# Ordering the vector engine's reuse of scratch across the blocks of the S5 output-map construction

A Trainium2 kernel in raw Bass, reviewed for correctness before it was run.

## The reference

~~~python
import math
import jax, jax.numpy as jnp
from jax import lax
import numpy as np
D_MODEL = 1024
BATCH = 1
SEQ = 256
DEPTH = 2
N_EVEN = (DEPTH + 1) // 2
N_ODD = DEPTH // 2
RMS_EPS = 1e-6
SSM_GROUP = 16
SSM_GROUPS = D_MODEL // SSM_GROUP
SSM_STATE = 64
SSM_CHUNK = 128
DT_MIN = 1e-3
DT_MAX = 1e-1
MLA_HEADS = 16
MLA_NOPE = 64
MLA_ROPE = 32
MLA_V = 64
MLA_QK = MLA_NOPE + MLA_ROPE
MLA_Q_RANK = 384
MLA_KV_RANK = 256
ROPE_THETA = 10000.0
Q_BLOCK = 128
FFN_DIM = 2816
N_EXPERTS = 8
TOP_K = 2
EXPERT_DIM = 1792
kernel_name = 'hybrid_s5_mla_moe_sandwich_adaln'
def rms_norm(x, g):
    xf = x.astype(jnp.float32)
    y = xf * lax.rsqrt(jnp.mean(xf * xf, axis=-1, keepdims=True) + RMS_EPS)
    return (y * g.astype(jnp.float32)).astype(x.dtype)
def modulate(h, shift, scale):
    return h * (1 + scale[:, None, :]) + shift[:, None, :]
def cmul(ar, ai, br, bi):
    return ar * br - ai * bi, ar * bi + ai * br
def s5_mixer(u, a_re, a_im, log_dt, b_re, b_im, c_re, c_im, d, w_glu):
    bsz, seq, _ = u.shape
    f32 = jnp.float32
    a_re = a_re.astype(f32)
    a_im = a_im.astype(f32)
    dt = jnp.exp(log_dt.astype(f32))[:, None]
    mag = jnp.exp(a_re * dt)
    ab_re, ab_im = mag * jnp.cos(a_im * dt), mag * jnp.sin(a_im * dt)
    den = a_re * a_re + a_im * a_im
    num_re, num_im = ab_re - 1.0, ab_im
    f_re = (num_re * a_re + num_im * a_im) / den
    f_im = (num_im * a_re - num_re * a_im) / den
    bb_re, bb_im = cmul(f_re[..., None], f_im[..., None], b_re.astype(f32), b_im.astype(f32))
    c_re = c_re.astype(f32)
    c_im = c_im.astype(f32)
    n_chunks = seq // SSM_CHUNK
    uf = u.astype(f32)
    u_chunks = uf.reshape(bsz, n_chunks, SSM_CHUNK, SSM_GROUPS, SSM_GROUP).transpose(1, 2, 0, 3, 4)
    a_el_re = jnp.broadcast_to(ab_re, (SSM_CHUNK, 1, SSM_GROUPS, SSM_STATE))
    a_el_im = jnp.broadcast_to(ab_im, (SSM_CHUNK, 1, SSM_GROUPS, SSM_STATE))
    def combine(e1, e2):
        a1r, a1i, b1r, b1i = e1
        a2r, a2i, b2r, b2i = e2
        ar, ai = cmul(a2r, a2i, a1r, a1i)
        br, bi = cmul(a2r, a2i, b1r, b1i)
        return ar, ai, br + b2r, bi + b2i
    def chunk_step(carry, u_c):
        h0r, h0i = carry
        bu_re = jnp.einsum('tbgh,gph->tbgp', u_c, bb_re)
        bu_im = jnp.einsum('tbgh,gph->tbgp', u_c, bb_im)
        acr, aci, hr, hi = lax.associative_scan(combine, (a_el_re, a_el_im, bu_re, bu_im), axis=0)
        pr, pi = cmul(acr, aci, h0r[None], h0i[None])
        hr = hr + pr
        hi = hi + pi
        y = jnp.einsum('tbgp,ghp->tbgh', hr, c_re) - jnp.einsum('tbgp,ghp->tbgh', hi, c_im)
        return (hr[-1], hi[-1]), y
    h_init = (jnp.zeros((bsz, SSM_GROUPS, SSM_STATE), f32), jnp.zeros((bsz, SSM_GROUPS, SSM_STATE), f32))
    _, ys = lax.scan(chunk_step, h_init, u_chunks)
    y = ys.transpose(2, 0, 1, 3, 4).reshape(bsz, seq, D_MODEL)
    y = (y + d.astype(f32) * uf).astype(u.dtype)
    z = jax.nn.gelu(y)
    gl = z @ w_glu
    return gl[..., :D_MODEL] * jax.nn.sigmoid(gl[..., D_MODEL:])
def rope(x, cos, sin):
    half = MLA_ROPE // 2
    xf = x.astype(jnp.float32)
    x1, x2 = xf[..., :half], xf[..., half:]
    return jnp.concatenate([x1 * cos - x2 * sin, x1 * sin + x2 * cos], axis=-1).astype(x.dtype)
def mla_mixer(h, positions, w_in, q_norm, kv_norm, w_uq, w_ukv, w_o):
    bsz, seq, _ = h.shape
    proj = h @ w_in
    cq = rms_norm(proj[..., :MLA_Q_RANK], q_norm)
    ckv = rms_norm(proj[..., MLA_Q_RANK:MLA_Q_RANK + MLA_KV_RANK], kv_norm)
    k_rope_in = proj[..., MLA_Q_RANK + MLA_KV_RANK:]
    q = (cq @ w_uq).reshape(bsz, seq, MLA_HEADS, MLA_QK)
    kv = (ckv @ w_ukv).reshape(bsz, seq, MLA_HEADS, MLA_NOPE + MLA_V)
    k_nope, v = kv[..., :MLA_NOPE], kv[..., MLA_NOPE:]
    half = MLA_ROPE // 2
    inv_freq = ROPE_THETA ** (-jnp.arange(half, dtype=jnp.float32) / half)
    ang = positions.astype(jnp.float32)[..., None, None] * inv_freq
    cos, sin = jnp.cos(ang), jnp.sin(ang)
    q = jnp.concatenate([q[..., :MLA_NOPE], rope(q[..., MLA_NOPE:], cos, sin)], axis=-1)
    k_rope = rope(k_rope_in[:, :, None, :], cos, sin)
    k = jnp.concatenate([k_nope, jnp.broadcast_to(k_rope, (bsz, seq, MLA_HEADS, MLA_ROPE))], axis=-1)
    n_blocks = seq // Q_BLOCK
    q_blocks = q.reshape(bsz, n_blocks, Q_BLOCK, MLA_HEADS, MLA_QK).transpose(1, 0, 2, 3, 4)
    key_idx = jnp.arange(seq)
    sm_scale = MLA_QK ** -0.5
    def attend(args):
        q_blk, blk = args
        q_idx = blk * Q_BLOCK + jnp.arange(Q_BLOCK)
        s = jnp.einsum('bqhd,bkhd->bhqk', q_blk, k, preferred_element_type=jnp.float32) * sm_scale
        s = jnp.where(key_idx[None, :] <= q_idx[:, None], s, -jnp.inf)
        p = jax.nn.softmax(s, axis=-1).astype(v.dtype)
        return jnp.einsum('bhqk,bkhd->bqhd', p, v)
    o = lax.map(attend, (q_blocks, jnp.arange(n_blocks)))
    o = o.transpose(1, 0, 2, 3, 4).reshape(bsz, seq, MLA_HEADS * MLA_V)
    return o @ w_o
def dense_swiglu(h, w_in, w_out):
    gu = h @ w_in
    return (jax.nn.silu(gu[..., :FFN_DIM]) * gu[..., FFN_DIM:]) @ w_out
def moe_swiglu(h, w_router, b_router, w_in, w_out):
    bsz, seq, d = h.shape
    t = h.reshape(-1, d)
    logits = (t @ w_router).astype(jnp.float32) + b_router.astype(jnp.float32)
    top_val, top_idx = lax.top_k(logits, TOP_K)
    top_w = jax.nn.softmax(top_val, axis=-1)
    comb = jnp.sum(jax.nn.one_hot(top_idx, N_EXPERTS, dtype=jnp.float32) * top_w[..., None], axis=1)
    out = jnp.zeros_like(t)
    for e in range(N_EXPERTS):
        gu = t @ w_in[e]
        y_e = (jax.nn.silu(gu[:, :EXPERT_DIM]) * gu[:, EXPERT_DIM:]) @ w_out[e]
        out = out + comb[:, e:e + 1].astype(t.dtype) * y_e
    return out.reshape(bsz, seq, d)
def setup_inputs(seed: int = 0) -> dict:
    key = jax.random.key(seed)
    ks = iter(jax.random.split(key, 32))
    f32 = jnp.float32
    def nrm(shape, scale):
        return jax.random.normal(next(ks), shape, f32) * scale
    x = nrm((BATCH, SEQ, D_MODEL), 1.0)
    c = nrm((BATCH, D_MODEL), 1.0)
    offset = jax.random.randint(next(ks), (BATCH, 1), 0, 4096, dtype=jnp.int32)
    positions = offset + jnp.arange(SEQ, dtype=jnp.int32)[None, :]
    norm_g = 1.0 + nrm((DEPTH, 4, D_MODEL), 0.01)
    w_ada = nrm((DEPTH, D_MODEL, 6 * D_MODEL), 0.5 * D_MODEL ** -0.5)
    b_ada = nrm((DEPTH, 6 * D_MODEL), 0.02)
    n_idx = jnp.arange(SSM_STATE, dtype=f32)
    ssm_a_re = -0.5 + nrm((N_EVEN, SSM_GROUPS, SSM_STATE), 0.01)
    ssm_a_im = math.pi * n_idx + nrm((N_EVEN, SSM_GROUPS, SSM_STATE), 0.01)
    ssm_log_dt = jax.random.uniform(next(ks), (N_EVEN, SSM_GROUPS), f32, math.log(DT_MIN), math.log(DT_MAX))
    ssm_b_re = nrm((N_EVEN, SSM_GROUPS, SSM_STATE, SSM_GROUP), (2 * SSM_GROUP) ** -0.5)
    ssm_b_im = nrm((N_EVEN, SSM_GROUPS, SSM_STATE, SSM_GROUP), (2 * SSM_GROUP) ** -0.5)
    ssm_c_re = nrm((N_EVEN, SSM_GROUPS, SSM_GROUP, SSM_STATE), (2 * SSM_STATE) ** -0.5)
    ssm_c_im = nrm((N_EVEN, SSM_GROUPS, SSM_GROUP, SSM_STATE), (2 * SSM_STATE) ** -0.5)
    ssm_d = nrm((N_EVEN, D_MODEL), 1.0)
    ssm_w_glu = nrm((N_EVEN, D_MODEL, 2 * D_MODEL), D_MODEL ** -0.5)
    ffn_w_in = nrm((N_EVEN, D_MODEL, 2 * FFN_DIM), D_MODEL ** -0.5)
    ffn_w_out = nrm((N_EVEN, FFN_DIM, D_MODEL), FFN_DIM ** -0.5)
    mla_w_in = nrm((N_ODD, D_MODEL, MLA_Q_RANK + MLA_KV_RANK + MLA_ROPE), D_MODEL ** -0.5)
    mla_q_norm = 1.0 + nrm((N_ODD, MLA_Q_RANK), 0.01)
    mla_kv_norm = 1.0 + nrm((N_ODD, MLA_KV_RANK), 0.01)
    mla_w_uq = nrm((N_ODD, MLA_Q_RANK, MLA_HEADS * MLA_QK), MLA_Q_RANK ** -0.5)
    mla_w_ukv = nrm((N_ODD, MLA_KV_RANK, MLA_HEADS * (MLA_NOPE + MLA_V)), MLA_KV_RANK ** -0.5)
    mla_w_o = nrm((N_ODD, MLA_HEADS * MLA_V, D_MODEL), (MLA_HEADS * MLA_V) ** -0.5)
    moe_w_router = nrm((N_ODD, D_MODEL, N_EXPERTS), D_MODEL ** -0.5)
    moe_b_router = nrm((N_ODD, N_EXPERTS), 0.01)
    moe_w_in = nrm((N_ODD, N_EXPERTS, D_MODEL, 2 * EXPERT_DIM), D_MODEL ** -0.5)
    moe_w_out = nrm((N_ODD, N_EXPERTS, EXPERT_DIM, D_MODEL), EXPERT_DIM ** -0.5)
    return {'x': x, 'c': c, 'positions': positions, 'norm_g': norm_g, 'w_ada': w_ada, 'b_ada': b_ada,
            'ssm_a_re': ssm_a_re, 'ssm_a_im': ssm_a_im, 'ssm_log_dt': ssm_log_dt,
            'ssm_b_re': ssm_b_re, 'ssm_b_im': ssm_b_im, 'ssm_c_re': ssm_c_re, 'ssm_c_im': ssm_c_im,
            'ssm_d': ssm_d, 'ssm_w_glu': ssm_w_glu, 'ffn_w_in': ffn_w_in, 'ffn_w_out': ffn_w_out,
            'mla_w_in': mla_w_in, 'mla_q_norm': mla_q_norm, 'mla_kv_norm': mla_kv_norm,
            'mla_w_uq': mla_w_uq, 'mla_w_ukv': mla_w_ukv, 'mla_w_o': mla_w_o,
            'moe_w_router': moe_w_router, 'moe_b_router': moe_b_router,
            'moe_w_in': moe_w_in, 'moe_w_out': moe_w_out}
def reference(x, c, positions, norm_g, w_ada, b_ada,
              ssm_a_re, ssm_a_im, ssm_log_dt, ssm_b_re, ssm_b_im, ssm_c_re, ssm_c_im,
              ssm_d, ssm_w_glu, ffn_w_in, ffn_w_out,
              mla_w_in, mla_q_norm, mla_kv_norm, mla_w_uq, mla_w_ukv, mla_w_o,
              moe_w_router, moe_b_router, moe_w_in, moe_w_out):
    c_act = jax.nn.silu(c)
    for i in range(DEPTH):
        j = i // 2
        mod = c_act @ w_ada[i] + b_ada[i]
        sh1, sc1, g1 = mod[:, :D_MODEL], mod[:, D_MODEL:2 * D_MODEL], mod[:, 2 * D_MODEL:3 * D_MODEL]
        sh2, sc2, g2 = mod[:, 3 * D_MODEL:4 * D_MODEL], mod[:, 4 * D_MODEL:5 * D_MODEL], mod[:, 5 * D_MODEL:]
        h = modulate(rms_norm(x, norm_g[i, 0]), sh1, sc1)
        if i % 2 == 0:
            h = s5_mixer(h, ssm_a_re[j], ssm_a_im[j], ssm_log_dt[j], ssm_b_re[j], ssm_b_im[j],
                         ssm_c_re[j], ssm_c_im[j], ssm_d[j], ssm_w_glu[j])
        else:
            h = mla_mixer(h, positions, mla_w_in[j], mla_q_norm[j], mla_kv_norm[j],
                          mla_w_uq[j], mla_w_ukv[j], mla_w_o[j])
        x = x + g1[:, None, :] * rms_norm(h, norm_g[i, 1])
        h = modulate(rms_norm(x, norm_g[i, 2]), sh2, sc2)
        if i % 2 == 0:
            h = dense_swiglu(h, ffn_w_in[j], ffn_w_out[j])
        else:
            h = moe_swiglu(h, moe_w_router[j], moe_b_router[j], moe_w_in[j], moe_w_out[j])
        x = x + g2[:, None, :] * rms_norm(h, norm_g[i, 3])
    return x
_drawn_inputs = setup_inputs
def setup_inputs(seed=0):
    import zlib
    import numpy as np
    out = dict(_drawn_inputs(seed))
    spreads = {}
    factors = {'norm_g': 3.461,
     'ssm_a_re': 8.0,
     'ssm_b_re': 2.941,
     'ssm_b_im': 3.047,
     'ssm_c_re': 4.09,
     'ssm_c_im': 3.07,
     'mla_q_norm': 8.0,
     'mla_kv_norm': 8.0,
     'moe_b_router': 12.352}
    for name, (base, spread) in spreads.items():
        noise = np.random.default_rng([zlib.crc32(name.encode()), seed]).standard_normal(out[name].shape)
        drawn = base * np.exp(spread * noise) if base else spread * noise
        out[name] = __import__('jax').numpy.asarray(drawn.astype(out[name].dtype))
    for name, factor in factors.items():
        out[name] = (out[name] * factor).astype(out[name].dtype)
    return out
~~~

## The kernel before

This version failed with a data race:

~~~text
RaceCondition: Single-core race (core 0)
WRITE(s5_rtmp_62) without proper synchronization with prior op READ(s5_rtmp_62) which is DVE instruction #194, but this WRITE is only synchronized with DVE instructions through #193.
Prior Instruction I-9545 : DVE TensorTensor wait:S[dve_chain]>=70 out=[dt.float32@s5_out_map_58_set+16:[[9216, 128], [144, 8], [1, 64]]] in=[dt.float32@s5_out_map_58_set+16:[[9216, 128], [144, 8], [1, 64]], dt.float32@s5_rtmp_62_set:[[1024, 128], [1, 512]]] op=AluOpType.subtract  update:S[o_low]++1
Current Instruction I-9549 : DVE TensorTensor out=[dt.float32@s5_rtmp_62_set:[[1024, 128], [1, 512]]] in=[dt.float32@c_t_77_set+640:[[1024, 128], [16, 8], [0, 4], [1, 16]], dt.float32@a_pow_78_set+361:[[576, 128], [9, 8], [1, 4], [0, 16]]] op=AluOpType.mult 
~~~

Parts that the change does not touch are left out, as marked.

~~~python
import math
from contextlib import ExitStack
import numpy as np
import concourse.bass as bass
from concourse import mybir
F32, F32R, I32, U32 = mybir.dt.float32, mybir.dt.float32r, mybir.dt.int32, mybir.dt.uint32
ALU, ACT, AX = mybir.AluOpType, mybir.ActivationFunctionType, mybir.AxisListType
P = 128
D = 1024
DT = D // P
SEQ = 256
TT = SEQ // P
EPS = 1e-6
NG, GH, NS, L = 64, 16, 64, 8
NJ = SEQ // L
GI = NG // 2
Y_ORDER = (0, 1, 4, 5, 2, 3, 6, 7)
FFN, NE, ED, FB = 2816, 8, 1792, 256
FSTEPS, MSTEPS = FFN // FB, ED // FB
H, NOPE, ROPE, VD = 16, 64, 32, 64
QK = NOPE + ROPE
QR, KR = 384, 256
PROJ = QR + KR + ROPE
HALF = ROPE // 2
SCALE = QK ** -0.5
NEG = -1e30
RING = 6
EARLY = 6
UNIT = 2048
NSEC = 12
GATES = (2, 5, 8, 11)
# ... lines 32 to 35 left out
ROUND = float(1.5 * 2 ** 23)
PI_SAFE = 3.1415925
# ... lines 38 to 54 left out
STREAM = raw_stream()
V_GLU = 0
V_FFN = 8
V_MLA = V_FFN + 3 * FSTEPS
V_MOE = V_MLA + 12
V_ALL = V_MOE + 3 * MSTEPS * NE
RAW_OF_ADA = {n: r for r, (k, n) in enumerate(STREAM) if k == "ada"}
RAW_OF_W = {n: r for r, (k, n) in enumerate(STREAM) if k == "w"}
# ... lines 63 to 73 left out
def program(nc, x_in, c_in, pos_in, norm_g, w_ada, b_ada, a_re, a_im, log_dt, b_re, b_im, c_re, c_im, d_in,
# ... lines 75 to 77 left out
    with ctx:
        KB = 1024
        BASE = 16512
        def at(name, shape, kb, dtype=F32):
            return nc.alloc_sbuf_tensor_at(name, shape, dtype, offset=BASE + int(kb * KB))
        def sem(name):
            return ctx.enter_context(nc.semaphore(name))
        def scratch(name, shape):
            return nc.dram_tensor(name, shape, F32, kind="Internal").ap()
        RAW = at("raw", [P, RING, UNIT], 0)
        HI = at("w_hi", [P, RING, UNIT], 48, F32R)
        LO = at("w_lo", [P, RING, UNIT], 96, F32R)
        RTC = [at("s5_in_map_re", [P, GI, P], 48), at("s5_in_map_im", [P, GI, P], 96)]
        G = at("s5_g", [P, 2, GI, NJ], 56)
        M = at("s5_chunk_map", [P, 2, 4, L, 8, GH], 64)
        S = at("s5_state", [P, 2, GI, NJ], 104)
        TD = at("s5_low_turned", [P, 2, 8, 2, 4 * GH], 104)
        O = at("s5_out_map", [P, 2, GI, L + 1, GH], 112)
        TAB = at("s5_phase", [P, 2, GI, NJ], 148)
        XN0 = at("xn0", [P, TT, D], 156)
        U = at("s5_u", [P, NG, NJ], 156)
        RTMP = at("s5_rtmp", [P, 2, 512], 164)
        R8T = at("s5_r8", [P, GI, NJ], 168)
        TMP = at("s5_tmp", [P, GI, NJ], 172)
        STRIPS = [at("s5_strip_a", [P, L, 8, GH], 180), at("s5_strip_b", [P, L, 8, GH], 176)]
        RBLKS = [at("s5_rblk_a", [P, 2, 4, L, GH], 180), at("s5_rblk_b", [P, 2, 4, L, GH], 143)]
        BB = at("s5_bb", [P, 2, GI, GH], 184)
        UT = at("u_t", [P, DT, L, NJ], 188)
        SHIFT = at("s5_shift", [P, 2, 3 * GH], 179)
        TURN = at("s5_turns", [P, 3, 8, GI], 112)
        YR = at("s5_y", [P, DT, L, NJ], 148)
        YT = at("y_t", [P, DT, SEQ], 56)
        BN = at("b_nat", [P, 2, GI, GH], 116)
        CN = at("c_nat", [P, 2, 4, 2, NS], 120)
        CT = at("c_t", [P, 2, GI, GH], 172)
        PW = at("a_pow", [P, 2, GI, L + 1], 176)
        PWR = at("a_pow_rev", [P, 2, GI, L], 132.5)
        SM = at("s5_small", [P, 36, GI], 134.5)
        ROWS = at("param_rows", [96, P], 139)
        AROWS = at("a_rows", [96, 2, NS], 139.5)
        LDT = at("ldt_rows", [96, 2], 140)
        AT = at("a_t", [P, 96], 140.5)
        X = at("x", [P, TT, D], 144)
        TOK = at("tok", [P, TT, D], 152)
        AH = at("act_hi", [P, DT, SEQ], 160, F32R)
        AL = at("act_lo", [P, DT, SEQ], 168, F32R)
        H32 = at("act_f32", [P, DT, SEQ], 176)
        JUNK = at("junk", [P, 2, D], 176)
        JUNK0 = at("junk0", [P, 2, D], 188)
        RES = at("res_tmp", [P, TT, D], 176)
        SQ = at("squares", [P, D], 188)
        PSQ = at("proj_squares", [P, 4, 512], 176)
        SG = at("glu_sig", [P, 2, TT, FB], 184)
        GTH = at("gt_hi", [P, 4, SEQ], 184, F32R)
        GTL = at("gt_lo", [P, 4, SEQ], 188, F32R)
        FS = at("ffn_silu", [P, 4, SEQ], 176)
        FP = at("ffn_prod", [P, 4, SEQ], 180)
        GROW = at("gate_row", [P, D], 192)
        WIDE = at("ada_wide", [P, 2, 256], 196)
        MROW = at("mod_rows", [4, 2, 256], 198)
        BROW = at("bias_rows", [4, 2, 256], 200)
        NROW = at("norm_rows", [4, 2, 256], 202)
        Q = at("q_tok", [P, TT, H, QK], 144)
        PR = at("mla_proj", [P, TT, PROJ], 152)
        CQH = at("cq_hi", [P, 5, SEQ], 160, F32R)
        CQL = at("cq_lo", [P, 5, SEQ], 165, F32R)
        KF = at("k_tok", [P, TT, H, QK], 176)
        VV = at("v_tok", [P, TT, H, VD], 188)
        OTH = at("o_hi", [P, DT, SEQ], 160, F32R)
        OTL = at("o_lo", [P, DT, SEQ], 168, F32R)
        QKT = at("qk_t", [QK, 2, 2, SEQ], 156)
        PB = at("probs", [P, 3, 384], 196)
        PTB = at("probs_t", [P, 2, 384], 200.5)
        RTM = at("rope_tmp", [P, 4, H, HALF], 199)
        C32 = at("cq_f32", [P, 5, SEQ], 176)
        ROT = at("rope_ang", [P, 8, TT, HALF], 196)
        XEH = at("xe_hi", [P, 2, DT, P], 160, F32R)
        XEL = at("xe_lo", [P, 2, DT, P], 168, F32R)
        ONE = at("one_hot", [P, 2, TT, P], 176)
        HOT = at("hot_cols", [P, 2, 2, TT], 178)
        YACC = at("y_acc", [P, TT, D], 184)
        YH = at("y_e_hi", [P, D], 192, F32R)
        YL = at("y_e_lo", [P, D], 179, F32R)
        XE32 = at("xe_f32", [P, DT, P], 192)
        EGH = at("e_hi", [P, 2, 2, P], 196, F32R)
        EGL = at("e_lo", [P, 2, 2, P], 198, F32R)
        ESI = at("e_silu", [P, 2, FB], 200)
        EPR = at("e_prod", [P, 2, FB], 202)
        TRI = at("tri", [P, P], 196)
        ONES = at("ones", [P, P], 196.5)
        WR = at("w_router_sb", [P, DT, NE], 197)
        BRT = at("b_router_sb", [P, NE], 198.5)
        VG = at("v_gate_up", [P, 2, DT, 2, FB], 0)
        VDN = at("v_down", [P, 2, 2, D], 32)
        VX = at("v_x", [P, DT, P], 160)
        VY = at("v_y", [P, D], 164)
        VT = at("v_prod_t", [P, 2, 2, P], 168)
        VC = at("v_cols", [P, 2, TT], 170)
        VH = at("v_one_hot", [P, 2, TT, P], 176)
        kc = 204
        IDENT = at("ident", [P, P], kc)
        VEC = at("vec_t", [P, 88], kc + .5)
        MOD = at("mod_t", [P, NSEC, DT], kc + .875)
        CS = at("rope_cs", [P, 2, TT, HALF], kc + 1.25)
        ST = at("stats", [P, 32], kc + 1.5)
        CB = at("c_bcast", [P, DT, 32], kc + 1.625)
        MASK = at("mask", [P, SEQ], kc + 1.625)
        PT = at("one_hot_t", [P, SEQ], kc + 1.625)
        PTR = at("one_hot_tr", [P, SEQ], kc + 1.625, F32R)
        IOTA = at("iota", [P, P], kc + 2.625)
        IOTI = nc.alloc_sbuf_tensor_at("iota_i", [P, P], I32, offset=BASE + int(142 * KB))
        PS = ctx.enter_context(nc.psum_tensor("ps", [P, 8, 512], F32))
        LG = at("logits", [P, TT, NE], 200)
        M8 = at("top8", [P, TT, 8], 200.125)
        I8 = nc.alloc_sbuf_tensor_at("top8_idx", [P, TT, 8], U32, offset=BASE + int(200.25 * KB))
        IF = at("top_idx_f", [P, TT, 2], 200.375)
        WT = at("top_w", [P, 4, TT], 200.5)
        SEL = at("sel", [P, 2, TT, NE], 200.625)
        COMB = at("comb", [P, TT, NE], 200.875)
        MSK = at("chosen", [P, TT, NE], 201)
        SLOT = at("slot_of", [P, TT, NE], kc + 3.125)
        COMBP = at("comb_keep", [P, TT, NE], kc + 3.125 + 0.0625)
        POSI = nc.alloc_sbuf_tensor_at("pos_i", [P, TT], I32, offset=BASE + int((kc + 3.125 + 0.125) * KB))
        POSF = at("pos_f", [P, TT], kc + 3.125 + .15625)
        EPSC = at("eps_c", [P, 1], kc + 3.125 + .1875)
        WSL = at("slot_w", [P, 1], kc + 3.125 + .28125)
        CNT = nc.alloc_sbuf_tensor_at("expert_counts", [P, 16], I32, offset=BASE + int((kc + 3.125 + .3125) * KB))
        INVF = at("inv_freq", [P, HALF], kc + 3.125 + .21875)
# ... lines 206 to 220 left out
        dt_ok, tre_ok, ang_ok, fun_ok, bb_ok, shift_ok = sems("dt_ok tre_ok ang_ok fun_ok bb_ok shift_ok")
        o_low, o_turn, o_zero = sems("o_low o_turn o_zero")
        rblk_ok, rt_ps, rt_ok, o_ok, strip_ps, strip_ok, m_zero, tab_ok = sems(
            "rblk_ok rt_ps rt_ok o_ok strip_ps strip_ok m_zero tab_ok")
# ... lines 225 to 957 left out
        def _(act):
# ... lines 959 to 1063 left out
            for j in range(4):
                act.wait_ge(o_low, 2 * j + 2)
                if j >= 2:
                    act.wait_ge(o_ok, j - 1)
# ... lines 1068 to 1249 left out
                        weighted_rows(e - 1, 1 - j, first and j == 1, False)
                    if not (first and tau == 0):
                        products_hi(i, tau - 1, first)
                    if up_next:
                        split_moe(i, nb)
                    split_moe(i, moe_units(first, last_pair, tau)[2])
                    act.wait_ge(unit_used, moe_at(i, moe_units(first, last_pair, tau)[1]) + 1)
                    if not (first and tau < 2):
                        act.wait_ge(e_prod, i * (2 * MSTEPS) + tau - 1)
                    af(ESI[:, tau % 2, :], PS[:, 4 + tau % 2, 0:FB], ACT.Silu).then_inc(e_silu, 1)
                    if s == 0 and not start:
                        slot_rows(e - 1, first and j == 1)
                    if s >= 5 and not end:
                        gather_columns(e + 1, 1 - j, s - 5, first=start)
            split_to(V_MOE + EARLY - 1)
            gather_columns(0, 0, 0, first=True)
            split_to(V_MOE + EARLY)
            gather_columns(0, 0, 1, bank=6)
            most = most_crowded(act)
            moe_loop(act, expert_pair)
            slot_rows(NE - 1, False)
            products_hi(NE // 2 - 1, 2 * MSTEPS - 1, False)
            weighted_rows(NE - 1, 1, False, True)
            def second_pass(e, k):
                for s in range(MSTEPS):
                    act.wait_ge(v_gu, k * MSTEPS + s + 1)
                    af(ESI[:, s % 2, :], PS[:, 4 + s % 2, 0:FB], ACT.Silu).then_inc(v_silu, 1)
                act.wait_ge(v_used, k * MSTEPS + MSTEPS)
                af(VY[:, :], PS[:, 0:2, :].rearrange("p a n -> p (a n)"), cp).then_inc(v_y, 1)
                act.wait_ge(v_acc, k + 1)
            second_passes(act, most, second_pass)
            sqrt_ahead(4)
            residual_stats(3, [YACC[:, tt, :] for tt in range(TT)], tok, [(acc_ok, 4 * NE - 2), (acc_ok, 4 * NE)])
            for tt in range(TT):
                act.wait_ge(res_ok, 3 * TT + tt + 1)
                act.dma_start(out[0, tt * P:(tt + 1) * P, :], X[:, tt, :]).then_inc(out_done, 16)
            act.wait_ge(out_done, 16 * TT)
            act.wait_ge(x_out, 16)
            for g in gate_out:
                act.wait_ge(g, 16)
        @block.vector
        def _(dve):
            chain = [0]
            v_ = nc.vector
            def link_(ins):
                link(dve, dch, chain, ins)
            tt_, ts_, stt = v_.tensor_tensor, v_.tensor_scalar, v_.scalar_tensor_tensor
            done = [0]
            def split_to(v_end):
                while done[0] < v_end:
                    v = done[0]
                    slot, w = v % RING, unit_width(v)
                    dve.wait_ge(hi_done, v + 1)
                    tt_(LO[:, slot, 0:w], RAW[:, RAW_OF_W[v] % RING, 0:w], HI[:, slot, 0:w].bitcast(F32), ALU.subtract)\
                        .then_inc(lo_done, 1)
                    done[0] += 1
            def cmul(out, x, y, t):
                tt_(out[0], x[0], y[0], ALU.mult)
                tt_(t[0], x[1], y[1], ALU.mult)
                tt_(out[1], x[0], y[1], ALU.mult)
                link_(tt_(t[1], x[1], y[0], ALU.mult))
                tt_(out[0], out[0], t[0], ALU.subtract)
                ins = tt_(out[1], out[1], t[1], ALU.add)
                return ins
            def reduce_angle(r, x, k, quarter):
                link_(ts_(k, x, INV_2PI, quarter, ALU.mult, ALU.add))
                link_(ts_(k, k, ROUND, None, ALU.add))
                link_(ts_(k, k, -ROUND, None, ALU.add))
                link_(stt(out=r, in0=k, scalar=-TWO_PI_1, in1=x, op0=ALU.mult, op1=ALU.add))
                link_(stt(out=r, in0=k, scalar=-TWO_PI_2, in1=r, op0=ALU.mult, op1=ALU.add))
                link_(stt(out=r, in0=k, scalar=-TWO_PI_3, in1=r, op0=ALU.mult, op1=ALU.add))
                if quarter:
                    link_(ts_(r, r, math.pi / 2, None, ALU.add))
                return ts_(r, r, PI_SAFE, -PI_SAFE, ALU.min, ALU.max)
            def sm(i, n=1):
                return SM[:, i, :] if n == 1 else SM[:, i:i + n, :]
            dve.wait_ge(a_in, 48)
            v_.tensor_copy(AROWS[64:96, :, :], LDT[64:96, :].unsqueeze(2).broadcast_to([32, 2, NS])).then_inc(ldt_ok, 1)
            dve.wait_ge(vec_ps, 1)
            v_.tensor_copy(VEC[:, 0:85], PS[:, 2, 0:85]).then_inc(vec_ok, 1)
            dve.wait_ge(at_ps, 1)
            v_.tensor_copy(AT[:, :], PS[:, 3, 0:96]).then_inc(at_ok, 1)
            dve.wait_ge(at_ok, 1)
            are, aim = AT[:, 0:32], AT[:, 32:64]
            tt_(sm(24), are, are, ALU.mult)
            link_(tt_(sm(25), aim, aim, ALU.mult))
            link_(tt_(sm(24), sm(24), sm(25), ALU.add))
            v_.reciprocal(sm(24), sm(24))
            dve.wait_ge(dt_ok, 1)
            tt_(sm(1), are, sm(0), ALU.mult).then_inc(tre_ok, 1)
            link_(tt_(sm(2), aim, sm(0), ALU.mult))
            for i, f in enumerate((1.0, 0.5, float(L), 1.0, float(L))):
                last = ts_(sm(8 + i), sm(2), f, None, ALU.mult)
            link_(last)
            link_(reduce_angle(sm(3, 3), sm(8, 3), sm(26, 3), 0.0))
            reduce_angle(sm(6, 2), sm(11, 2), sm(26, 2), 0.25).then_inc(ang_ok, 1)
            for k in range(4):
                last = ts_(TURN[:, 0, k, :], sm(2), float(2 * L << k), None, ALU.mult)
            link_(last)
            link_(reduce_angle(TURN[:, 1, 0:4, :], TURN[:, 0, 0:4, :], TURN[:, 2, 0:4, :], 0.0))
            reduce_angle(TURN[:, 1, 4:8, :], TURN[:, 0, 0:4, :], TURN[:, 2, 0:4, :], 0.25).then_inc(ang_ok, 1)
            dve.wait_ge(cact_ok, 1)
            v_.tensor_copy(CB[:, :, :], ST[:, 24:32].unsqueeze(2).broadcast_to([P, DT, 32])).then_inc(cb_ok, 1)
            dve.wait_ge(fun_ok, 2)
            ar, ai = PW[:, 0, :, 1], PW[:, 1, :, 1]
            v_.memset(PW[:, 0, :, 0], 1.0)
            v_.memset(PW[:, 1, :, 0], 0.0)
            tt_(ar, sm(18), sm(16), ALU.mult)
            tt_(ai, sm(18), sm(13), ALU.mult)
            link_(ts_(sm(25), sm(18), 1.0, None, ALU.add))
            tt_(sm(25), sm(19), sm(25), ALU.mult)
            link_(tt_(sm(26), sm(14), sm(14), ALU.mult))
            link_(tt_(sm(25), sm(25), sm(16), ALU.mult))
            link_(stt(out=sm(25), in0=sm(26), scalar=-2.0, in1=sm(25), op0=ALU.mult, op1=ALU.add))
            tt_(sm(27), sm(25), are, ALU.mult)
            tt_(sm(28), ai, aim, ALU.mult)
            tt_(sm(29), ai, are, ALU.mult)
            link_(tt_(sm(30), sm(25), aim, ALU.mult))
            tt_(sm(27), sm(27), sm(28), ALU.add)
            link_(tt_(sm(29), sm(29), sm(30), ALU.subtract))
            tt_(sm(31), sm(27), sm(24), ALU.mult)
            link_(tt_(sm(32), sm(29), sm(24), ALU.mult))
            def pw(t0, t1):
                return [PW[:, c, :, t0:t1] for c in range(2)]
            def tmp(n):
                return [RTMP[:, i, 0:GI * n].rearrange("p (g n) -> p g n", g=GI) for i in range(2)]
            link_(cmul(pw(2, 3), pw(1, 2), pw(1, 2), tmp(1)))
            for m in (2, 4):
                y = [a.broadcast_to([P, GI, m]) for a in pw(m, m + 1)]
                link_(cmul(pw(m + 1, 2 * m + 1), pw(1, m + 1), y, tmp(m)))
            for t in range(L):
                last = v_.tensor_copy(PWR[:, :, :, t], PW[:, 0:2, :, L - 1 - t])
            ts_(PW[:, 0, :, 8], PW[:, 1, :, 4], -1.0, None, ALU.mult)
            link_(last)
            tb = [RTMP[:, i, :].rearrange("p (g h) -> p g h", g=GI) for i in range(2)]
            dve.wait_ge(bn_in, 64)
            fb = [sm(31 + i).unsqueeze(2).broadcast_to([P, GI, GH]) for i in range(2)]
            cmul([BB[:, c, :, :] for c in range(2)], fb, [BN[:, c, :, :] for c in range(2)], tb).then_inc(bb_ok, 1)
            dve.wait_ge(bb_ok, 1)
            def r_block(r):
                g = slice(4 * r, 4 * r + 4)
                if r:
                    dve.wait_ge(rblk_ok, 2 * r)
                if r >= 2:
                    dve.wait_ge(rt_ps, 2 * r - 2)
                sh = [P, 4, L, GH]
                p = [PWR[:, c, g, :].unsqueeze(3).broadcast_to(sh) for c in range(2)]
                b = [BB[:, c, g, :].unsqueeze(2).broadcast_to(sh) for c in range(2)]
                o = [RBLKS[r % 2][:, c, :, :, :] for c in range(2)]
                t = [RTMP[:, i, :].rearrange("p (g t h) -> p g t h", g=4, t=L) for i in range(2)]
                tt_(o[0], p[0], b[0], ALU.mult)
                tt_(t[0], p[1], b[1], ALU.mult)
                tt_(o[1], p[0], b[1], ALU.mult)
                link_(tt_(t[1], p[1], b[0], ALU.mult))
                tt_(o[0], o[0], t[0], ALU.subtract).then_inc(rblk_ok, 1)
                tt_(o[1], o[1], t[1], ALU.add).then_inc(rblk_ok, 1)
            def mod_rows(s):
                dve.wait_ge(row_in[s % 2], 16 * (s // 2 + 1))
                dve.wait_ge(bias_in[s % 2], 32 * (s // 2 + 1))
                rows = MROW[:, s % 2, :]
                if s in GATES:
                    link_(tt_(rows, rows, BROW[:, s % 2, :], ALU.add))
                    tt_(rows, rows, NROW[:, s % 2, :], ALU.mult).then_inc(mrow_ok, 1)
                else:
                    tt_(rows, rows, BROW[:, s % 2, :], ALU.add).then_inc(mrow_ok, 1)
            def mod_columns(s):
                bank = (4 if s < 6 else 6) + s % 2
                n = sum(1 for i in range(s + 1) if i not in GATES)
                dve.wait_ge(mod_ps, n)
                src = PS[:, bank, 256:256 + DT]
                l, kind = divmod(s, 6)
                if kind in (1, 4):
                    w = VEC[:, (4 * l + (0 if kind == 1 else 2)) * DT:(4 * l + (0 if kind == 1 else 2) + 1) * DT]
                    stt(out=MOD[:, s, :], in0=src, scalar=1.0, in1=w, op0=ALU.add, op1=ALU.mult).then_inc(mod_ok, 1)
                else:
                    v_.tensor_copy(MOD[:, s, :], src).then_inc(mod_ok, 1)
            def norm_rows(m, src, dst):
                for tt in range(TT):
                    dve.wait_ge(n_rt, TT * m + tt + 1)
                    link_(v_.reciprocal(ST[:, 8 + tt:9 + tt], ST[:, 6 + tt:7 + tt]))
                    ts_(dst[:, tt, :], src[:, tt, :], ST[:, 8 + tt:9 + tt], None, ALU.mult).then_inc(n_tok, 1)
            def columns(m, dt):
                s = 6 * (m // 2) + 3 * (m % 2)
                return MOD[:, s + 1, dt:dt + 1], MOD[:, s, dt:dt + 1]
            def norm_columns(m, split=True):
                dve.wait_ge(mod_ok, 2 * (m + 1))
                for dt in range(DT):
                    dve.wait_ge(n_ps, 4 * m + dt // 2 + 1)
                    a, b = columns(m, dt)
                    ts_(H32[:, dt, :], PS[:, (0, 0, 4, 0)[m] + dt // 2, (dt % 2) * SEQ:(dt % 2 + 1) * SEQ], a, b, ALU.mult, ALU.add)\
                        .then_inc(n_f32, 1)
                    if split and dt >= 2:
                        norm_lo(m, dt - 2)
                if split:
                    norm_lo(m, DT - 2)
                    norm_lo(m, DT - 1)
            def norm_lo(m, dt):
                dve.wait_ge(n_hi, DT * (m - 1) + dt + 1)
                tt_(AL[:, dt, :], H32[:, dt, :], AH[:, dt, :].bitcast(F32), ALU.subtract).then_inc(n_lo, 1)
            def o_base(j):
                lags, sh, g = slice(1, 5), [P, 8, 4, GH], slice(8 * j, 8 * j + 8)
                cr, ci = [CT[:, c, g, :].unsqueeze(2).broadcast_to(sh) for c in range(2)]
                pr, pi = [PW[:, c, g, lags].unsqueeze(3).broadcast_to(sh) for c in range(2)]
                dst = [O[:, c, g, lags, :] for c in range(2)]
                t0, t1 = [RTMP[:, c, :].rearrange("p (g t h) -> p g t h", g=8, t=4) for c in range(2)]
                tt_(dst[0], cr, pr, ALU.mult)
                tt_(dst[1], ci, pr, ALU.mult)
                tt_(t0, ci, pi, ALU.mult)
                link_(tt_(t1, cr, pi, ALU.mult))
                tt_(dst[0], dst[0], t0, ALU.subtract).then_inc(o_low, 1)
                stt(out=dst[1], in0=dst[1], scalar=-1.0, in1=t1, op0=ALU.mult, op1=ALU.subtract).then_inc(o_low, 1)
            def o_high(j):
                dve.wait_ge(o_turn, j + 1)
                dve.wait_ge(o_low, 2 * j + 2)
                for k in range(8):
                    gi = 8 * j + k
                    last = stt(out=O[:, :, gi, 5:9, :].rearrange("p c t h -> p c (t h)"),
                               in0=O[:, :, gi, 1:5, :].rearrange("p c t h -> p c (t h)"), scalar=PW[:, 0, gi, 4:5],
                               in1=TD[:, j % 2, k, :, :], op0=ALU.mult, op1=ALU.add)
                last.then_inc(o_ok, 1)
            r_block(0)
            norm_rows(0, XN0, XN0)
            for r in range(1, 6):
                r_block(r)
            mod_rows(0)
            mod_rows(1)
            mod_columns(0)
            mod_columns(1)
            for r in range(6, 8):
                r_block(r)
            dve.wait_ge(rblk_ok, 16)
            v_.memset(TAB[:, 0, :, 0:1], 1.0)
            link_(v_.memset(TAB[:, 1, :, 0:1], 0.0))
            dve.wait_ge(fun_ok, 3)
            for k in range(5):
                m = 1 << k
                z = [TURN[:, 0, 3 + k, :], TURN[:, 0, k - 1, :]] if k else [sm(17), sm(15)]
                y = [a.unsqueeze(2).broadcast_to([P, GI, m]) for a in z]
                link_(cmul([TAB[:, c, :, m:2 * m] for c in range(2)], [TAB[:, c, :, 0:m] for c in range(2)], y, tmp(m)))
            v_.memset(R8T[:, :, 0:1], 0.0)
            v_.tensor_copy(R8T[:, :, 1:], sm(20).unsqueeze(2).broadcast_to([P, GI, NJ - 1])).then_inc(tab_ok, 1)
            dve.wait_ge(tab_ok, 1)
            dve.wait_ge(ct_ok, 2)
            dve.wait_ge(rt_ps, 16)
            for j in range(4):
                o_base(j)
                if j:
                    o_high(j - 1)
                if j == 2:
                    mod_rows(2)
            mod_rows(3)
            o_high(3)
            mod_columns(3)
            flat = lambda a: a.rearrange("p g j -> p (g j)")
            dve.wait_ge(v_ps, 2)
            link_(v_.memset(S[:, :, :, 0:1], 0.0))
            for hf in range(2):
                g = slice(16 * hf, 16 * hf + 16)
                cos, sin, t, r8 = TAB[:, 0, g, :], TAB[:, 1, g, :], TMP[:, g, :], R8T[:, g, :]
                vr, vi = [PS[:, 2 * c + hf, :].rearrange("p (g j) -> p g j", j=NJ) for c in range(2)]
                gr, gim = [G[:, c, g, :] for c in range(2)]
                tt_(gr, vr, cos, ALU.mult)
                link_(tt_(t, vi, sin, ALU.mult))
                tt_(gim, vi, cos, ALU.mult)
                link_(tt_(gr, gr, t, ALU.add))
                tt_(t, vr, sin, ALU.mult).then_inc(s_ok, 1)
                dve.wait_ge(s_ok, 2 * hf + 1)
                link_(tt_(gim, gim, t, ALU.subtract))
                for a in (gr, gim):
                    last = v_.tensor_tensor_scan(flat(a), flat(r8), flat(a), 0.0, ALU.mult, ALU.add)
                link_(last)
                sr, si = [S[:, c, g, 1:] for c in range(2)]
                g0, g1 = [a[:, :, 0:NJ - 1] for a in (gr, gim)]
                cos, sin, t = [a[:, :, 0:NJ - 1] for a in (cos, sin, t)]
                tt_(sr, g0, cos, ALU.mult)
                link_(tt_(t, g1, sin, ALU.mult))
                tt_(si, g1, cos, ALU.mult)
                link_(tt_(sr, sr, t, ALU.subtract))
                link_(tt_(t, g0, sin, ALU.mult))
                tt_(si, si, t, ALU.add).then_inc(s_ok, 1)
            def skip_term(hf):
                for k, q in enumerate((hf, hf + 2)):
                    src = PS[:, q, :]
                    v_.transpose(YR[:, 2 * q:2 * q + 2, :, :].rearrange("p d t j -> p (d t j)"), src).then_inc(yr_ok, 1)
                for k, q in enumerate((hf, hf + 2)):
                    dve.wait_ge(yr_ok, 2 * hf + k + 1)
                    for dt in (2 * q, 2 * q + 1):
                        stt(out=YT[:, dt, :].rearrange("p (j t) -> p t j", t=L), in0=UT[:, dt, :, :], scalar=VEC[:, 64 + dt:65 + dt],
                            in1=YR[:, dt, :, :], op0=ALU.mult, op1=ALU.add).then_inc(yt_ok, 1)
            def z_lo(n):
                dt = Y_ORDER[2 * n]
                dve.wait_ge(zh_ok, n + 1)
                tt_(AL[:, dt:dt + 2, :], H32[:, dt:dt + 2, :], AH[:, dt:dt + 2, :].bitcast(F32), ALU.subtract).then_inc(zl_ok, 2)
            dve.wait_ge(y_ps, 3)
            skip_term(0)
            split_to(1)
            mod_rows(4)
            dve.wait_ge(y_ps, 4)
            skip_term(1)
            for n in range(4):
                z_lo(n)
            split_to(2)
            mod_columns(4)
            mod_rows(5)
            split_to(6)
            for n in range(4):
                for tt in range(TT):
                    dve.wait_ge(sig_ok, 2 * n + tt + 1)
                    tt_(TOK[:, tt, n * FB:(n + 1) * FB], PS[:, 2 * (n % 2) + tt, 0:FB], SG[:, n % 2, tt, :], ALU.mult)\
                        .then_inc(glu_ok, 1)
                split_to(min(8 + 2 * n, V_FFN + 4))
            split_to(V_FFN + 4)
            def residual(n, rows, ready):
                dve.wait_ge(gate_in, 16 * (n + 1))
                def gated(tt):
                    dve.wait_ge(*ready[tt])
                    return tt_(RES[:, tt, :], rows[tt], GROW[:, :], ALU.mult)
                if n in (0, 3):
                    gated(0)
                for tt in range(TT):
                    if n in (0, 3):
                        last = gated(1) if tt == 0 else None
                    else:
                        last = gated(tt)
                    if last is not None:
                        link_(last)
                    dve.wait_ge(r_rt, TT * n + tt + 1)
                    link_(v_.reciprocal(ST[:, 18 + tt:19 + tt], ST[:, 16 + tt:17 + tt]))
                    stt(out=X[:, tt, :], in0=RES[:, tt, :], scalar=ST[:, 18 + tt:19 + tt], in1=X[:, tt, :],
                        op0=ALU.mult, op1=ALU.add).then_inc(res_ok, 1)
            banked = [PS[:, 2 * tt:2 * tt + 2, :].rearrange("p a n -> p (a n)") for tt in range(TT)]
            dve.wait_ge(x_ld, 32)
            residual(0, [TOK[:, tt, :] for tt in range(TT)], [(glu_ok, 7), (glu_ok, 8)])
            norm_rows(1, X, TOK)
            norm_columns(1)
            for t in range(FSTEPS):
                va = V_FFN + 3 * t - (1 if t else 0)
                for ft in range(2):
                    f = 2 * t + ft
                    split_to(va + 4 + ft if t else V_FFN + 3 + ft)
                    dve.wait_ge(f_silu, f + 1)
                    if f >= 4:
                        dve.wait_ge(f_hi, f - 3)
                    tt_(FP[:, f % 4, :], FS[:, f % 4, :], PS[:, 4 + f % 2, SEQ:2 * SEQ], ALU.mult).then_inc(f_prod, 1)
                    if ft == 0 and t:
                        split_to(va + 5)
                    dve.wait_ge(f_hi, f + 1)
                    tt_(GTL[:, f % 4, :], FP[:, f % 4, :], GTH[:, f % 4, :].bitcast(F32), ALU.subtract).then_inc(f_lo, 1)
                    if ft == 1 and t % 2:
                        mod_rows(6 + t // 2)
                    if ft == 1 and t and t % 2 == 0 and 5 + t // 2 not in GATES:
                        mod_columns(5 + t // 2)
                split_to(va + 6 if t else V_FFN + 5)
            mod_rows(NSEC - 1)
            residual(1, banked, [(r_ss, TT + 1), (r_ss, TT + 2)])
            norm_rows(2, X, TOK)
            norm_columns(2)
            split_to(V_MLA + 6)
            dve.wait_ge(pos_ld, 16)
            dve.wait_ge(iota_ok, 1)
            link_(v_.tensor_copy(POSF[:, :], POSI[:, :]))
            for tt in range(TT):
                last = ts_(ROT[:, 0, tt, :], INVF[:, :], POSF[:, tt:tt + 1], None, ALU.mult)
            link_(last)
            link_(reduce_angle(ROT[:, 2, :, :], ROT[:, 0, :, :], ROT[:, 1, :, :], 0.0))
            reduce_angle(ROT[:, 3, :, :], ROT[:, 0, :, :], ROT[:, 1, :, :], 0.25).then_inc(cs_arg, 1)
            dve.wait_ge(p_rt, 1)
            link_(v_.reciprocal(ST[:, 8:12], ST[:, 4:8]))
            for tt in range(TT):
                q, kv = PR[:, tt, 0:QR], PR[:, tt, QR:QR + KR]
                ts_(q, q, ST[:, 8 + tt:9 + tt], None, ALU.mult)
                ts_(kv, kv, ST[:, 10 + tt:11 + tt], None, ALU.mult).then_inc(p_nrm, 1)
            for i in range(5):
                dve.wait_ge(p_ps, min(i - i % 2 + 2, 5))
                ts_(C32[:, i, :], PS[:, (6, 7, 5)[i // 2], (i % 2) * SEQ:(i % 2 + 1) * SEQ], VEC[:, 80 + i:81 + i], None,
                    ALU.mult).then_inc(p_f32, 1)
            for i in range(5):
                dve.wait_ge(p_hi, i + 1)
                tt_(CQL[:, i, :], C32[:, i, :], CQH[:, i, :].bitcast(F32), ALU.subtract).then_inc(p_lo, 1)
            dve.wait_ge(p_lo, 5)
            dve.wait_ge(cs_ok, 1)
            dve.wait_ge(gate_out[3], 16)
            def rotate(dst, src, tt, n):
                sh = [P, n, HALF]
                cos, sin = [CS[:, i, tt, :].unsqueeze(1).broadcast_to(sh) for i in range(2)]
                x1, x2 = src[:, :, 0:HALF], src[:, :, HALF:]
                r = [RTM[:, i, 0:n, :] for i in range(4)]
                tt_(r[0], x1, cos, ALU.mult)
                tt_(r[1], x2, sin, ALU.mult)
                tt_(r[2], x1, sin, ALU.mult)
                link_(tt_(r[3], x2, cos, ALU.mult))
                tt_(dst[:, :, 0:HALF], r[0], r[1], ALU.subtract)
                return tt_(dst[:, :, HALF:], r[2], r[3], ALU.add)
            for tt in range(TT):
                kr = PR[:, tt, QR + KR:].unsqueeze(1)
                link_(rotate(kr, kr, tt, 1))
                v_.tensor_copy(KF[:, tt, :, NOPE:], kr.broadcast_to([P, H, ROPE])).then_inc(k_rope, 2)
            dve.wait_ge(k_rope, 4)
            split_to(V_MLA + 8)
            for tt in range(TT):
                if tt:
# ... lines 1651 to 1847 left out
_NAMES = ["x", "c", "positions", "norm_g", "w_ada", "b_ada", "ssm_a_re", "ssm_a_im", "ssm_log_dt", "ssm_b_re",
          "ssm_b_im", "ssm_c_re", "ssm_c_im", "ssm_d", "ssm_w_glu", "ffn_w_in", "ffn_w_out", "mla_w_in", "mla_q_norm",
          "mla_kv_norm", "mla_w_uq", "mla_w_ukv", "mla_w_o", "moe_w_router", "moe_b_router", "moe_w_in", "moe_w_out"]
_KEEP = ("x", "c", "positions", "norm_g", "w_ada", "b_ada")
def kernel(**inputs):
# ... lines 1853 to 1856 left out
    for name in _NAMES:
# ... lines 1858 to 1861 left out
        args.append(nc.dram_tensor(f"in_{name}", a.shape, mybir.dt.from_np(a.dtype), kind="ExternalInput").ap())
    args.append(nc.dram_tensor("out_0", (1, SEQ, D), F32, kind="ExternalOutput").ap())
# ... lines 1864 to 1867 left out
~~~

## The change

The S5 output map `O` is built in four blocks of eight state groups. `o_base(j)` forms lags 1 to 4 on the vector engine, ScalarE writes the cross terms into `TD`, and `o_high(j)` multiplies by the fourth power to get lags 5 to 8. Every `o_base` uses the same scratch `RTMP`, so each block after the first now waits on `o_low` until the previous block's last two instructions have read it. The interleaving of `o_base(j)` with `o_high(j - 1)` stays as it was.

~~~diff
--- before.py
+++ after.py
@@ -1446,8 +1446,10 @@
             def norm_lo(m, dt):
                 dve.wait_ge(n_hi, DT * (m - 1) + dt + 1)
                 tt_(AL[:, dt, :], H32[:, dt, :], AH[:, dt, :].bitcast(F32), ALU.subtract).then_inc(n_lo, 1)
             def o_base(j):
+                if j:
+                    dve.wait_ge(o_low, 2 * j)
                 lags, sh, g = slice(1, 5), [P, 8, 4, GH], slice(8 * j, 8 * j + 8)
                 cr, ci = [CT[:, c, g, :].unsqueeze(2).broadcast_to(sh) for c in range(2)]
                 pr, pi = [PW[:, c, g, lags].unsqueeze(3).broadcast_to(sh) for c in range(2)]
                 dst = [O[:, c, g, lags, :] for c in range(2)]
~~~

## The check

The check is the build for the chip, then a run in the instruction-level simulator with its race detector on. The run must end, and the outputs must be finite and agree with the reference within bounds. The ways it can end:

A. it passes
B. a data race: two accesses to the same memory (SBUF, PSUM or DRAM) that nothing orders, a PSUM bank conflict among them
C. a semaphore race: a wait that different increments can meet, or an increment or clear that is not ordered with a wait and can change what the wait sees
D. deadlock or hang: instructions wait on each other for ever, whether the build finds the cycle, the simulator stops, or the run times out
E. NaN or inf turns up in an output or on the way
F. wrong values: finite, but they differ from the reference by more than the check allows
G. a read of memory that was never written or still holds another tile's data, or an access out of bounds
H. the build refuses the kernel: no space, an operand or instruction that the hardware rules do not allow, or a check of the builder such as low-precision accumulation
I. the chip stops the program with an error

## The review, before the run

**The reported hazard: `RTMP` across `o_base` blocks.** The readers are the last two instructions of a block, and each does `.then_inc(o_low, 1)`. After block j-1 the count is 2j, and the new line is `dve.wait_ge(o_low, 2 * j)`.
- j=1 waits for 2, j=2 for 4 and j=3 for 6. Each is met exactly by the blocks before it.
- The waits cover both readers, so the race on `t0`, and the same race on `t1`, is closed for every trip.
- Block 0 is covered by `dve.wait_ge(tab_ok, 1)`, which follows the last `cmul` using `tmp(m)`.

**Deadlock and semaphore races.** In the visible code the vector engine raises `o_low` itself, earlier in its own order, so the new wait cannot block for ever. ScalarE's waits of `2 * j + 2` are unaffected. No clear of `o_low` is visible.

**`TD` double buffer.** ScalarE writes half `j % 2` after `o_low` 2j+2, and from j=2 also after `o_ok` j-1. That orders it behind `o_high(j - 2)`, which read the same half. `o_high(j)` waits on `o_turn` j+1 and `o_low` 2j+2. Safe.

**`O` itself.** `o_base` writes lags 1:5 of its own eight groups. `o_high` reads those and writes lags 5:9. Blocks do not overlap.

**`CT` under `TMP` (both at 172).** The last visible `CT` reads are in `o_base(3)`. `o_high(3)` waits `o_low` 8 before the scan writes `TMP`. Safe on this engine.

**Numerics.** `O` holds (Re, -Im). With `PW[:, 0, :, 8]` set to minus the imaginary fourth power, the high half needs I'·a4i and -R·a4i as turned terms, which fits the two-plane `TD`. `PWR` uses only powers 0 to 7, so slot 8 is free. Shapes and build are unchanged from a version that reached the simulator.

**Least trusted: `S` over `TD`.** Both are at 104 and both are 8 KB.
- `o_high(3)` reads `TD[:, 1, ...]`, bytes 108K to 112K.
- Soon afterwards the vector engine runs `link_(v_.memset(S[:, :, :, 0:1], 0.0))`. `S[:, 1, gi, 0]` lies at 108K + 128·gi, inside those bytes. This is a same-engine write after read, the kind of pair the detector has just reported.
- The latest visible self-synchronisation is `o_low` 8, which ends at `o_base(3)`. `o_high(3)` raises `o_ok` to 4, but no visible vector instruction waits for it.
- Program order is not enough for this detector. The Trainium skill's VectorE page also says the pipeline DRAIN is no data-visibility fence.

Two foreign waits stand between, and either could carry the order transitively.
- `dve.wait_ge(v_ps, 2)` probably cannot. `RTC[1]` occupies 96 to 112 and so also overlaps `TD`. The matmuls that read it must finish before ScalarE's first `TD` write, so `v_ps` should reach 2 before any `o_high`.
- `mod_columns(3)` waits `mod_ps` 3. Its visible source is `mod_rows(3)`, issued before `o_high(3)`. That covers `o_high(2)` but not `o_high(3)`, unless TensorE waits for `o_ok` 4 ahead of that transpose. The TensorE code is not shown, and the placement looks meant to overlap the transpose with `o_high(3)`.

If TensorE does not wait there, `dve.wait_ge(o_ok, 4)` is missing before the memset. The later writes to `S` are covered by the link on that memset.

**Also unseen.** `STRIPS[1]` at 176 overlaps `PW`, which `o_high(3)` reads as a scalar, so its writer needs `o_ok` 4. ScalarE's first `TD` write needs the `RTC[1]` readers finished. The lag-0 writer behind `o_zero` may read `CT` before `TMP` replaces it.

The added wait is correct and closes its own race. The block rewrite has at least one further same-engine reuse with no visible ordering.

Chances: A 37, B 52, C 1, D 3, E 1, F 4, G 1, H 1, I 0.

Forecast: B

## The result

The version failed with a data race.

~~~text
RaceCondition: Single-core race (core 0)
WRITE(s5_state_56) without proper synchronization with prior op READ(s5_low_turned_57) which is DVE instruction #241, but this WRITE is only synchronized with DVE instructions through #240.
Prior Instruction I-9611 : DVE TensorScalarPtr wait:S[o_low]>=8 out=[dt.float32@s5_out_map_58_set+3536:[[9216, 128], [4608, 2], [1, 64]]] in=[dt.float32@s5_out_map_58_set+3472:[[9216, 128], [4608, 2], [1, 64]], dt.float32@a_pow_78_set+220:[[576, 128], [1, 1]], dt.float32@s5_low_turned_57_set+1024:[[2048, 128], [1, 128]]] op0=AluOpType.mult reverse0=False op1=AluOpType.add reverse1=False apply_transpose=False is_tensor_scalar_addr=False is_scalar_tensor_tensor=True is_tensor_tensor_scan=False negate_second_output=False 
Current Instruction I-9622 : DVE Memset wait:S[v_ps]>=2 out=[dt.float32@s5_state_56_set:[[2048, 128], [32, 64]]] mode=Const constant=0  update:S[dve_chain]++1
~~~

## The repair

A later version passed the same check. Against the failing version:

~~~diff
--- before.py
+++ after.py
@@ -1496,18 +1496,19 @@
             for j in range(4):
                 o_base(j)
                 if j:
                     o_high(j - 1)
                 if j == 2:
                     mod_rows(2)
             mod_rows(3)
             o_high(3)
             mod_columns(3)
+            dve.wait_ge(o_ok, 4)
             flat = lambda a: a.rearrange("p g j -> p (g j)")
             dve.wait_ge(v_ps, 2)
             link_(v_.memset(S[:, :, :, 0:1], 0.0))
             for hf in range(2):
                 g = slice(16 * hf, 16 * hf + 16)
                 cos, sin, t, r8 = TAB[:, 0, g, :], TAB[:, 1, g, :], TMP[:, g, :], R8T[:, g, :]
                 vr, vi = [PS[:, 2 * c + hf, :].rearrange("p (g j) -> p g j", j=NJ) for c in range(2)]
                 gr, gim = [G[:, c, g, :] for c in range(2)]
                 tt_(gr, vr, cos, ALU.mult)
~~~

## Why

The fault is a write after read on one engine, across two names for the same bytes. `TD = at("s5_low_turned", [P, 2, 8, 2, 4 * GH], 104)` and `S = at("s5_state", [P, 2, GI, NJ], 104)` share all 2048 floats per partition.

**The two instructions.** The prior one, #241, reads `a_pow` at +220, which is 24·9 + 4, so `gi` is 24. It reads `s5_low_turned` at +1024, which is `TD[:, 1, 0]`. With `gi = 8 * j + k`, that is j = 3, k = 0: the first instruction of `o_high(3)`, and its printed wait `o_low>=8` agrees. The current one is `link_(v_.memset(S[:, :, :, 0:1], 0.0))`, which writes floats 0, 32, …, 2016. Four of these (1024, 1056, 1088, 1120) fall in the 128 floats that #241 reads. Each of the eight instructions of `o_high(3)` is hit in the same way; the tool names the first.

**Why coverage stops at #240.** The earlier message gives #194 as the `dst[0]` subtract of `o_base(0)`, the fifth of six instructions, so that block is #190–195. Counting on:
- `o_base(1)` is #196–201 and `o_high(0)` is #202–209.
- `o_base(2)` is #210–215 and `o_high(1)` is #216–223.
- `mod_rows(2)`, a gate section, has two instructions, #224–225.
- `o_base(3)` is #226–231 and `o_high(2)` is #232–239.
- `mod_rows(3)` has one instruction, #240.
- `o_high(3)` is #241–248.

So the memset is ordered after the add of `mod_rows(3)` and after no later vector instruction. The fitting path is that add's `mrow_ok` increment, then TensorE, then the `mod_ps` count of 3 that `mod_columns(3)` waits for. TensorE's code is left out, so the path is inferred; the cut-off at #240 is what the tool printed. The memset's own wait, `v_ps>=2`, carried no later vector work either. `o_low` stops at 8, raised by `o_base(3)`, before `o_high(3)` begins.

**What the change did.** The wait on `o_low` of 2j in `o_base` is correct. The new run went past the old `RTMP` report and stopped at a later pair. The missing order before the memset was already in the version before: these lines are outside the diff, and the earlier report came first.

**The repair.** `dve.wait_ge(o_ok, 4)` is its only line. `o_high` ends with `last.then_inc(o_ok, 1)` on the k = 7 instruction, once per j, and the code shown has no other increment of `o_ok`, so 4 is reached only when #248 completes. The detector counts one engine's work as "through" a number, so this covers #241–248 together. All four increments belong to vector instructions issued ahead of the wait, so the wait cannot hang. It stands after `mod_columns(3)`, so the copy of that section is still issued before the wait.

This is a cure and does not merely silence the check: the memset now waits on the completion of the last reader of `TD`. The later version passed with this line alone added. The evidence does not settle which semaphore carried the order up to #240.

## On a chip

Harm on a chip is not shown. The Trainium skill's VectorE page measures stale data for an unsynchronised read after write between consecutive instructions, and says that one intervening Vector instruction removes it. This pair is a write after read, and the code puts the copy of `mod_columns(3)` between the last `TD` reader and the memset, so the checker may be the only one to object; nothing printed measures this case.

## The review in hindsight

The review was right, and it named the failing pair and the missing line before the run. The deciding step was laying `S` over `TD` by address: "`S[:, 1, gi, 0]` lies at 108K + 128·gi, inside those bytes". It then asked which wait on the vector engine covers `o_high(3)`, and found "`o_high(3)` raises `o_ok` to 4, but no visible vector instruction waits for it".

It also tested the two foreign waits in between. It said that `mod_columns(3)` "covers `o_high(2)` but not `o_high(3)`", and the tool's cut-off at #240, the add of `mod_rows(3)`, is exactly that boundary. Its proviso about TensorE was fair, since that code is left out. The proposed `dve.wait_ge(o_ok, 4)` is the later repair, ahead of the same memset. No real flaw shows in the steps that led to the forecast.

## What to carry to other kernels

When a race report is fixed by one wait, keep walking forward: a detector that stops at the first pair can hide the next one, as `RTMP` hid `S` over `TD` here. For hand-placed buffers, compare address ranges and not names, and treat the vector engine's program order as no order. For each reuse, find what shows the last reader complete, such as the semaphore it raises (here `o_ok`, at its full count), and check that the writer is ordered after it. Of the waiting engine's own earlier work, a wait on another engine's semaphore covers only what that engine had itself waited for, directly or through a third, before the increment, so count to which instruction it reaches.
